# Expert stage of the PEER block: the vector engine's transposes of raw expert_u quarters run one quarter further ahead of the hi/lo split

A Trainium2 kernel in raw Bass, reviewed for correctness before it was run.

## The reference

~~~python
import jax
import jax.numpy as jnp
from jax import lax
import numpy as np
D_MODEL = 2048
BATCH = 1
SEQ = 512
DEPTH = 1
SB_HEADS = 16
SB_HEAD_DIM = 64
SB_WIDTH = SB_HEADS * SB_HEAD_DIM
SB_BLOCK = 128
RWKV_HEADS = 16
RWKV_HEAD_DIM = 64
RWKV_WIDTH = RWKV_HEADS * RWKV_HEAD_DIM
DECAY_LORA = 64
ICLR_LORA = 64
GATE_LORA = 160
N_SHIFT_MIX = 6
GN_EPS = 64e-5
IN_COLS = 3 * SB_WIDTH + 4 * RWKV_WIDTH + 2 * D_MODEL
IN_SPLITS = (SB_WIDTH, 2 * SB_WIDTH, 3 * SB_WIDTH,
             3 * SB_WIDTH + RWKV_WIDTH, 3 * SB_WIDTH + 2 * RWKV_WIDTH,
             3 * SB_WIDTH + 3 * RWKV_WIDTH, 3 * SB_WIDTH + 4 * RWKV_WIDTH,
             3 * SB_WIDTH + 4 * RWKV_WIDTH + D_MODEL)
PEER_HEADS = 8
PEER_TOPK = 16
N_KEYS = 128
N_EXPERTS = N_KEYS * N_KEYS
PEER_KEY_DIM = 256
PEER_CHUNK = 128
PLE_DIM = 256
LN_EPS = 1e-5
DEEPNORM_ALPHA = (2 * DEPTH) ** 0.25
DEEPNORM_BETA = (8 * DEPTH) ** -0.25
kernel_name = 'hybrid_stickbreak_rwkv7_peer_block'
def _layer_norm(x, g, b):
    xf = x.astype(jnp.float32)
    mu = jnp.mean(xf, axis=-1, keepdims=True)
    var = jnp.mean(jnp.square(xf - mu), axis=-1, keepdims=True)
    return ((xf - mu) * lax.rsqrt(var + LN_EPS) * g + b).astype(x.dtype)
def _shift_lerp(z, mu):
    prev = jnp.pad(z, ((0, 0), (1, 0), (0, 0)))[:, :-1]
    return z + (prev - z) * mu
def _stick_breaking_attention(q, k, v):
    b, t, h, dh = q.shape
    n_blocks = t // SB_BLOCK
    scale = dh ** -0.5
    q_blocks = q.reshape(b, n_blocks, SB_BLOCK, h, dh).transpose(1, 0, 3, 2, 4)
    k_t = k.transpose(0, 2, 1, 3)
    v_t = v.transpose(0, 2, 1, 3)
    key_pos = jnp.arange(t)
    starts = jnp.arange(n_blocks) * SB_BLOCK
    def block(args):
        q_blk, start = args
        z = jnp.einsum('bhqd,bhkd->bhqk', q_blk, k_t).astype(jnp.float32) * scale
        q_pos = start + jnp.arange(SB_BLOCK)
        causal = key_pos[None, :] < q_pos[:, None]
        log_keep = jnp.where(causal, jax.nn.log_sigmoid(-z), 0.0)
        log_later = lax.cumsum(log_keep, axis=3, reverse=True) - log_keep
        w = jnp.where(causal, jnp.exp(jax.nn.log_sigmoid(z) + log_later), 0.0)
        return jnp.einsum('bhqk,bhkd->bhqd', w.astype(v_t.dtype), v_t)
    out = lax.map(block, (q_blocks, starts))
    return out.transpose(1, 0, 3, 2, 4).reshape(b, t, h * dh)
def _rwkv7_scan(r, log_w, k, v, a_vec, b_vec):
    bsz, _, h, n = r.shape
    def step(state, inp):
        r_t, lw_t, k_t, v_t, a_t, b_t = inp
        sa = jnp.einsum('bhvk,bhk->bhv', state, a_t)
        state = (state * jnp.exp(lw_t)[:, :, None, :]
                 + sa[..., None] * b_t[:, :, None, :]
                 + v_t[..., None] * k_t[:, :, None, :])
        return state, jnp.einsum('bhvk,bhk->bhv', state, r_t)
    xs = tuple(z.astype(jnp.float32).transpose(1, 0, 2, 3) for z in (r, log_w, k, v, a_vec, b_vec))
    _, y = lax.scan(step, jnp.zeros((bsz, h, n, n), jnp.float32), xs)
    return y.transpose(1, 0, 2, 3)
def _rwkv7_time_mix(r_in, k_in, v_in, c_in, mu, w0, w_lora1, w_lora2, a0, a_lora1, a_lora2,
                    g_lora1, g_lora2, k_k, k_a, r_k, lnx_w, lnx_b):
    bsz, t, _ = r_in.shape
    def heads(z):
        return z.reshape(bsz, t, RWKV_HEADS, RWKV_HEAD_DIM)
    r = _shift_lerp(r_in, mu[0])
    k = _shift_lerp(k_in, mu[1])
    v = _shift_lerp(v_in, mu[2])
    xw = _shift_lerp(c_in, mu[3])
    xa = _shift_lerp(c_in, mu[4])
    xg = _shift_lerp(c_in, mu[5])
    w = -jax.nn.softplus(-(w0 + jnp.tanh(xw @ w_lora1) @ w_lora2)) - 0.5
    log_decay = -jnp.exp(w.astype(jnp.float32))
    a = jax.nn.sigmoid(a0 + (xa @ a_lora1) @ a_lora2)
    g = jax.nn.sigmoid(xg @ g_lora1) @ g_lora2
    kk = heads(k * k_k).astype(jnp.float32)
    kk = kk / jnp.maximum(jnp.sqrt(jnp.sum(kk * kk, axis=-1, keepdims=True)), 1e-12)
    k = k * (1.0 + (a - 1.0) * k_a)
    rh, kh, vh, ah = heads(r), heads(k), heads(v), heads(a)
    y = _rwkv7_scan(rh, heads(log_decay), kh, vh, -kk, kk * ah)
    mean = jnp.mean(y, axis=-1, keepdims=True)
    var = jnp.mean(jnp.square(y - mean), axis=-1, keepdims=True)
    y = ((y - mean) * lax.rsqrt(var + GN_EPS)).reshape(bsz, t, RWKV_WIDTH) * lnx_w + lnx_b
    bonus = jnp.sum(rh * kh * r_k, axis=-1, keepdims=True) * vh
    y = y.astype(r_in.dtype) + bonus.reshape(bsz, t, RWKV_WIDTH)
    return y * g
def _peer_ffn(x, w_q, sub_keys, expert_u, expert_v):
    bsz, t, d = x.shape
    q = (x @ w_q).reshape(bsz, t, PEER_HEADS, 2, PEER_KEY_DIM // 2)
    s = jnp.einsum('bthcd,cnd->bthcn', q, sub_keys).astype(jnp.float32)
    top_s, top_i = lax.top_k(s, PEER_TOPK)
    cand_s = top_s[..., 0, :, None] + top_s[..., 1, None, :]
    cand_i = top_i[..., 0, :, None] * N_KEYS + top_i[..., 1, None, :]
    cand_s = cand_s.reshape(bsz, t, PEER_HEADS, PEER_TOPK * PEER_TOPK)
    cand_i = cand_i.reshape(bsz, t, PEER_HEADS, PEER_TOPK * PEER_TOPK)
    best_s, best_pos = lax.top_k(cand_s, PEER_TOPK)
    expert_idx = jnp.take_along_axis(cand_i, best_pos, axis=-1)
    gate = jax.nn.softmax(best_s, axis=-1)
    n_chunks = (bsz * t) // PEER_CHUNK
    n_sel = PEER_HEADS * PEER_TOPK
    xs = x.reshape(n_chunks, PEER_CHUNK, d)
    idx = expert_idx.reshape(n_chunks, PEER_CHUNK, n_sel)
    gs = gate.reshape(n_chunks, PEER_CHUNK, n_sel).astype(x.dtype)
    def chunk(args):
        xc, ic, gc = args
        u = jnp.take(expert_u, ic, axis=0)
        act = jax.nn.gelu(jnp.einsum('cd,cjd->cj', xc, u), approximate=False) * gc
        return jnp.einsum('cj,cjd->cd', act, jnp.take(expert_v, ic, axis=0))
    return lax.map(chunk, (xs, idx, gs)).reshape(bsz, t, d)
def setup_inputs(seed: int = 0) -> dict:
    key = jax.random.key(seed)
    ks = jax.random.split(key, 32)
    f32 = jnp.float32
    L = DEPTH
    def nrm(k, shape, scale):
        return jax.random.normal(k, shape, f32) * scale
    return {
        'x': nrm(ks[0], (BATCH, SEQ, D_MODEL), 1.0),
        'p': nrm(ks[1], (DEPTH, BATCH, SEQ, PLE_DIM), 1.0),
        'w_in': nrm(ks[2], (L, D_MODEL, IN_COLS), D_MODEL ** -0.5),
        'rwkv_mu': jax.random.uniform(ks[3], (L, N_SHIFT_MIX, RWKV_WIDTH), f32),
        'rwkv_w0': jax.random.uniform(ks[4], (L, RWKV_WIDTH), f32, -2.0, 1.0),
        'rwkv_w_lora1': nrm(ks[5], (L, RWKV_WIDTH, DECAY_LORA), RWKV_WIDTH ** -0.5),
        'rwkv_w_lora2': nrm(ks[6], (L, DECAY_LORA, RWKV_WIDTH), 0.1 * DECAY_LORA ** -0.5),
        'rwkv_a0': nrm(ks[7], (L, RWKV_WIDTH), 0.1),
        'rwkv_a_lora1': nrm(ks[8], (L, RWKV_WIDTH, ICLR_LORA), RWKV_WIDTH ** -0.5),
        'rwkv_a_lora2': nrm(ks[9], (L, ICLR_LORA, RWKV_WIDTH), 0.5 * ICLR_LORA ** -0.5),
        'rwkv_g_lora1': nrm(ks[10], (L, RWKV_WIDTH, GATE_LORA), RWKV_WIDTH ** -0.5),
        'rwkv_g_lora2': nrm(ks[11], (L, GATE_LORA, RWKV_WIDTH), GATE_LORA ** -0.5),
        'rwkv_k_k': 0.85 + nrm(ks[12], (L, RWKV_WIDTH), 0.05),
        'rwkv_k_a': 1.0 + nrm(ks[13], (L, RWKV_WIDTH), 0.05),
        'rwkv_r_k': nrm(ks[14], (L, RWKV_HEADS, RWKV_HEAD_DIM), 0.1),
        'rwkv_lnx_w': 1.0 + nrm(ks[15], (L, RWKV_WIDTH), 0.02),
        'rwkv_lnx_b': nrm(ks[16], (L, RWKV_WIDTH), 0.02),
        'w_up_a': nrm(ks[17], (L, SB_WIDTH, D_MODEL), SB_WIDTH ** -0.5),
        'w_up_b': nrm(ks[18], (L, RWKV_WIDTH, D_MODEL), RWKV_WIDTH ** -0.5),
        'w_o': nrm(ks[19], (L, D_MODEL, D_MODEL), DEEPNORM_BETA * D_MODEL ** -0.5),
        'ln1_w': 1.0 + nrm(ks[20], (L, D_MODEL), 0.02),
        'ln1_b': nrm(ks[21], (L, D_MODEL), 0.02),
        'peer_w_q': nrm(ks[22], (L, D_MODEL, PEER_HEADS * PEER_KEY_DIM), D_MODEL ** -0.5),
        'peer_sub_keys': nrm(ks[23], (L, 2, N_KEYS, PEER_KEY_DIM // 2), (PEER_KEY_DIM // 2) ** -0.5),
        'peer_u': nrm(ks[24], (L, N_EXPERTS, D_MODEL), D_MODEL ** -0.5),
        'peer_v': nrm(ks[25], (L, N_EXPERTS, D_MODEL), DEEPNORM_BETA),
        'ple_w_gate': nrm(ks[26], (L, D_MODEL, D_MODEL), D_MODEL ** -0.5),
        'ple_w_proj': nrm(ks[27], (L, PLE_DIM, D_MODEL), DEEPNORM_BETA * PLE_DIM ** -0.5),
        'ln2_w': 1.0 + nrm(ks[28], (L, D_MODEL), 0.02),
        'ln2_b': nrm(ks[29], (L, D_MODEL), 0.02),
    }
def reference(x, p, w_in, rwkv_mu, rwkv_w0, rwkv_w_lora1, rwkv_w_lora2, rwkv_a0, rwkv_a_lora1,
              rwkv_a_lora2, rwkv_g_lora1, rwkv_g_lora2, rwkv_k_k, rwkv_k_a, rwkv_r_k, rwkv_lnx_w,
              rwkv_lnx_b, w_up_a, w_up_b, w_o, ln1_w, ln1_b, peer_w_q, peer_sub_keys, peer_u, peer_v,
              ple_w_gate, ple_w_proj, ln2_w, ln2_b):
    bsz, t, _ = x.shape
    for i in range(DEPTH):
        proj = x @ w_in[i]
        sb_q, sb_k, sb_v, rw_r, rw_k, rw_v, rw_c, gate_a, gate_b = jnp.split(proj, IN_SPLITS, axis=-1)
        y_a = _stick_breaking_attention(
            sb_q.reshape(bsz, t, SB_HEADS, SB_HEAD_DIM),
            sb_k.reshape(bsz, t, SB_HEADS, SB_HEAD_DIM),
            sb_v.reshape(bsz, t, SB_HEADS, SB_HEAD_DIM)) @ w_up_a[i]
        y_b = _rwkv7_time_mix(
            rw_r, rw_k, rw_v, rw_c, rwkv_mu[i], rwkv_w0[i], rwkv_w_lora1[i], rwkv_w_lora2[i],
            rwkv_a0[i], rwkv_a_lora1[i], rwkv_a_lora2[i], rwkv_g_lora1[i], rwkv_g_lora2[i],
            rwkv_k_k[i], rwkv_k_a[i], rwkv_r_k[i], rwkv_lnx_w[i], rwkv_lnx_b[i]) @ w_up_b[i]
        mixed = (jax.nn.sigmoid(gate_a) * y_a + jax.nn.sigmoid(gate_b) * y_b) @ w_o[i]
        x = _layer_norm(DEEPNORM_ALPHA * x + mixed, ln1_w[i], ln1_b[i])
        ffn = _peer_ffn(x, peer_w_q[i], peer_sub_keys[i], peer_u[i], peer_v[i])
        ple = jax.nn.sigmoid(x @ ple_w_gate[i]) * (p[i] @ ple_w_proj[i])
        x = _layer_norm(DEEPNORM_ALPHA * x + ffn + ple, ln2_w[i], ln2_b[i])
    return x
_drawn_inputs = setup_inputs
def setup_inputs(seed=0):
    import zlib
    import numpy as np
    out = dict(_drawn_inputs(seed))
    spreads = {}
    factors = {'rwkv_w_lora1': 4.77,
     'rwkv_w_lora2': 4.732,
     'rwkv_k_k': 4.881,
     'rwkv_lnx_w': 3.706,
     'rwkv_lnx_b': 4.149,
     'ln2_w': 2.735,
     'ln2_b': 2.851}
    for name, (base, spread) in spreads.items():
        noise = np.random.default_rng([zlib.crc32(name.encode()), seed]).standard_normal(out[name].shape)
        drawn = base * np.exp(spread * noise) if base else spread * noise
        out[name] = jnp.asarray(drawn.astype(out[name].dtype))
    for name, factor in factors.items():
        out[name] = (out[name] * factor).astype(out[name].dtype)
    return out
~~~

## The kernel before

This version passed the check below.

Parts that the change does not touch are left out, as marked.

~~~python
import itertools
import math
from contextlib import ExitStack
import concourse.bass as bass
from concourse import mybir
P = 128
T = 512
D = 2048
KT = D // P
NB = T // P
IN_COLS = 11264
F32 = mybir.dt.float32
F32R = mybir.dt.float32r
U32 = mybir.dt.uint32
ALU = mybir.AluOpType
ACT = mybir.ActivationFunctionType
AX = mybir.AxisListType.X
def semaphores(nc, ctx, prefix):
    made = []
    def sem(name):
        made.append(nc.alloc_semaphore(prefix + name))
        return made[-1]
# ... lines 23 to 67 left out
TURNED = IN_COLS // P
# ... lines 69 to 73 left out
def project_in(nc, x, w_in, proj_t, expert_u, turned_d):
    GW = 256
    NQ = IN_COLS // P
    Q = 4
# ... lines 78 to 80 left out
    with ExitStack() as ctx:
        sem = semaphores(nc, ctx, "a_")
        def sb(name, shape, dt=F32):
            return ctx.enter_context(nc.sbuf_tensor("a_" + name, shape, dt))
# ... lines 85 to 92 left out
        ps = ctx.enter_context(nc.psum_tensor("a_ps", [P, 8, T], F32))
# ... lines 94 to 217 left out
L = 64
NC = T // L
HD = 64
W = 1024
MB = W // P
H = W // HD
OFF_R = 3 * W
PARAMS = ["rwkv_w0", "rwkv_a0", "rwkv_k_k", "rwkv_k_a", "rwkv_r_k", "rwkv_lnx_w", "rwkv_lnx_b"]
DECAY = -math.exp(-0.5)
def rwkv_prepare(nc, proj_t, rwkv_mu, vecs, w_lora1, w_lora2, a_lora1, a_lora2, g_lora1, g_lora2,
# ... lines 228 to 230 left out
    with ExitStack() as ctx:
        def sb(name, shape, dt=F32):
            return ctx.enter_context(nc.sbuf_tensor("b_" + name, shape, dt))
# ... lines 234 to 266 left out
        ps = ctx.enter_context(nc.psum_tensor("b_ps", [P, 8, T], F32))
# ... lines 268 to 272 left out
        NV = 6 + len(PARAMS)
# ... lines 274 to 531 left out
def rwkv_scan(nc, ar_d, bk_t_d, g_d, v_d, decay_d, wt_d, y_d):
    with ExitStack() as ctx:
        def sb(name, shape, dt=F32):
            return ctx.enter_context(nc.sbuf_tensor("s_" + name, shape, dt))
# ... lines 536 to 546 left out
        ps = ctx.enter_context(nc.psum_tensor("s_ps", [P, 8, T], F32))
# ... lines 548 to 557 left out
        X, U, Y, S = (bank_pair(n) for n in range(4))
# ... lines 559 to 680 left out
NPAIR = MB
EXP_LN_SET = 6
def attention_and_inverse(nc, proj_t, at_d, g_d, wt_d):
# ... lines 684 to 686 left out
    TOTAL = sum(width)
    with ExitStack() as ctx:
        def sb(name, shape, dt=F32):
            return ctx.enter_context(nc.sbuf_tensor("d_" + name, shape, dt))
# ... lines 691 to 701 left out
        ps = ctx.enter_context(nc.psum_tensor("d_ps", [P, 8, T], F32))
# ... lines 703 to 889 left out
GN_EPS = 64e-5
LN_EPS = 1e-5
ALPHA = 2 ** 0.25
GATE_A, GATE_B = 7 * MB, 7 * MB + KT
def rwkv_finish(nc, y_d, cols_d, bonus_d, gate_d, yb2):
    with ExitStack() as ctx:
        def sb(name, shape, dt=F32):
            return ctx.enter_context(nc.sbuf_tensor("e_" + name, shape, dt))
# ... lines 898 to 906 left out
        ps = ctx.enter_context(nc.psum_tensor("e_ps", [P, 8, T], F32))
# ... lines 908 to 976 left out
def mix(nc, proj_t, at_d, yb2, w_up_a, w_up_b, mixed):
    GB, GW, G = 2, 256, D // 256
    UNITS = 2 * KT
    with ExitStack() as ctx:
        def sb(name, shape, dt=F32):
            return ctx.enter_context(nc.sbuf_tensor("m_" + name, shape, dt))
# ... lines 983 to 988 left out
        ps = ctx.enter_context(nc.psum_tensor("m_ps", [P, 8, T], F32))
# ... lines 990 to 1021 left out
        def _(pe):
            for v in range(UNITS):
                j, s = divmod(v, 2)
                pe.wait_ge(w_lo, v + 1)
                if j >= 4:
# ... lines 1027 to 1033 left out
        def part_of(eng, part, v):
            j, s = divmod(v, 2)
            g, b = divmod(j, GB)
            q = 2 * (g % 2) + s
            eng.wait_ge(raw_in[q], 16 * (g // 2 + 1))
# ... lines 1039 to 1065 left out
        def _(dve):
# ... lines 1067 to 1075 left out
            for j in range(KT):
# ... lines 1077 to 1079 left out
                if j >= 1:
                    lo_of(j - 1)
                g, b = divmod(j, GB)
                one, two = (gt[g % 2][:, s, b, :] for s in range(2))
                dve.wait_ge(opened, g + 1)
# ... lines 1085 to 1091 left out
class Norm:
    def __init__(self, nc, ctx, prefix, sem, early=False):
        self.rings = NB if early else 2
        self.early = early
        self.stats = [ctx.enter_context(nc.sbuf_tensor(f"{prefix}_stats{u}", [P, 4, 6], F32)) for u in range(self.rings)]
        self.mv = [ctx.enter_context(nc.sbuf_tensor(f"{prefix}_mv{u}", [P, 3], F32)) for u in range(self.rings)]
# ... lines 1098 to 1137 left out
def out_project(nc, mixed, w_o, x, ln_w, ln_b, x1_d):
    GW, G = 512, D // 512
    KQ = 4
    PIECES = G * (KT // KQ)
    with ExitStack() as ctx:
        def sb(name, shape, dt=F32):
            return ctx.enter_context(nc.sbuf_tensor("o_" + name, shape, dt))
# ... lines 1145 to 1151 left out
        ps = ctx.enter_context(nc.psum_tensor("o_ps", [P, 8, T], F32))
# ... lines 1153 to 1177 left out
        def _(pe):
            for q in range(PIECES):
                g, kq = divmod(q, KQ)
                pe.wait_ge(w_lo, q + 1)
                for n in range(NB):
# ... lines 1183 to 1264 left out
PH = 8
TOPK = 16
NKEY = 128
LEAST = -3.0e38
SEL = PH * TOPK
PD = 256
FETCH = P + P // 2
DENSE = T - FETCH
PAIR = P // 2
def route(nc, x2, w_q, sub_keys, p_in, w_gate, w_proj, x1_d, found, gates, fetch_idx, fetch_gates, base_d, xs_d):
    GW = 256
    NJ = 2 * PH
    CW, CG, KQ, KP = 512, D // 512, 4, PD // P
    PIECE = KT // KQ + 1
    NR = CG * PIECE
    with ExitStack() as ctx:
        def sb(name, shape, dt=F32):
            return ctx.enter_context(nc.sbuf_tensor("f_" + name, shape, dt))
# ... lines 1283 to 1306 left out
        ps = ctx.enter_context(nc.psum_tensor("f_ps", [P, 8, T], F32))
# ... lines 1308 to 1346 left out
        def piece_of(eng, part, r):
# ... lines 1348 to 1350 left out
            else:
                g, kq = divmod(r - 2, PIECE)
                if kq < PIECE - 2:
                    eng.wait_ge(piece_used, (PIECE - 2) * g + kq + 1)
# ... lines 1355 to 1383 left out
        def _(sp):
# ... lines 1385 to 1405 left out
            for r in range(NR):
                if r < 4:
                    sp.wait_ge(w_lo, NJ - 2 + 2 * (r // 2))
                else:
                    sp.wait_ge(g_lo, r - 3)
                g, kq = divmod(r, PIECE)
                sp.dma_start(raw_piece(r), pjv[g] if kq == PIECE - 1 else gv[g, kq]).then_inc(piece_in[r % 4], 16)
                if kq == PIECE - 1 and g >= 1:
# ... lines 1414 to 1424 left out
        def _(pe):
# ... lines 1426 to 1458 left out
            for r in range(NR):
                g, kq = divmod(r, PIECE)
                pe.wait_ge(g_lo, r + 1)
                for n in range(NB):
# ... lines 1463 to 1484 left out
        def _(act):
# ... lines 1486 to 1524 left out
            for r in range(2, NR):
                piece_of(act, "hi", r)
                g, kq = divmod(r, PIECE)
                if kq == 0 and g >= 1:
                    open_gates(g - 1)
# ... lines 1530 to 1617 left out
def gate_matrix(nc, found, gates, gate_d):
    QUAD = 4
    NQ = P // QUAD
    SKIP = (FETCH - P) // QUAD
    UNITS = DENSE // QUAD
    RING = 4
    with ExitStack() as ctx:
        def sb(name, shape, dt=F32):
            return ctx.enter_context(nc.sbuf_tensor("g_" + name, shape, dt))
# ... lines 1627 to 1634 left out
        ps = ctx.enter_context(nc.psum_tensor("g_ps", [P, 8, T], F32))
# ... lines 1636 to 1671 left out
        def _(act):
# ... lines 1673 to 1675 left out
            for u in range(UNITS):
                n, v = divmod(u + SKIP, NQ)
                act.wait_ge(made, u + 1)
                if n >= 2 and v == 0:
                    act.wait_ge(grid_stored[n % 2], 16 * (n // 2))
                act.copy(grid[n % 2][:, :, v * QUAD:(v + 1) * QUAD],
                         ps[:, 4 + u % RING, :].rearrange("p (i b) -> p b i", b=NKEY)).then_inc(grid_kept, 1)
        @block.vector
        def _(dve):
            dve.wait_ge(const, 3)
            dve.tensor_copy(iota_f[:, :], iota[:, :]).then_inc(named, 1)
            dve.wait_ge(named, 1)
            for u in range(UNITS):
                n, v = divmod(u + SKIP, NQ)
                dve.wait_ge(kept, n + 1)
                if u >= RING:
                    dve.wait_ge(made, u - RING + 1)
                for i in range(QUAD):
                    t = v * QUAD + i
                    first, second, gate = (by_choice[n][:, c, t:t + 1] for c in range(3))
                    dve.tensor_scalar(left[u % RING][:, i, :], iota_f[:, :], second, gate, ALU.is_equal, ALU.mult)
                    ins = dve.tensor_scalar(right[u % RING][:, i, :], iota_f[:, :], first, None, ALU.is_equal)
                ins.then_inc(ones_made, 1)
def experts(nc, x1_d, xs_d, gate_d, fetch_idx, fetch_gates, expert_u, turned_d, expert_v, yt, y_fetch):
    STEPS = NKEY
    GRP, Q = 4, 4
    GROUPS = STEPS // GRP
    CH = KT
    HB, YB = 2, 6
    AR, RR, VR, WR = 7, 4, 3, 3
    JOBS = SEL + PAIR
    with ExitStack() as ctx:
        def sb(name, shape, dt=F32):
            return ctx.enter_context(nc.sbuf_tensor("h_" + name, shape, dt))
        sem = semaphores(nc, ctx, "h_")
        xs = [sb(f"xs{p}", [P, KT, DENSE], F32R) for p in range(2)]
        u_raw = [sb(f"u_raw{r}", [P, D]) for r in range(2)]
        u_turn = [sb(f"u_turn{r}", [P, Q, P]) for r in range(2)]
        ut = [[sb(f"ut{p}{r}", [P, Q, P], F32R) for r in range(WR)] for p in range(2)]
        v_raw = [sb(f"v_raw{r}", [P, GRP, 2 * P]) for r in range(VR)]
        v = [[sb(f"v{p}{r}", [P, GRP, P], F32R) for r in range(WR)] for p in range(2)]
        a = [[sb(f"a{p}{r}", [P, DENSE], F32R) for r in range(AR)] for p in range(2)]
        gt = [sb(f"gt{r}", [P, DENSE]) for r in range(2)]
        hid = [sb(f"hid{r}", [P, DENSE]) for r in range(2)]
        rows = [sb(f"rows{r}", [P, D]) for r in range(RR)]
        x1 = [sb(f"x1_{n}", [P, D]) for n in ("first", "pair")]
        dots, acts = sb("dots", [P, JOBS]), sb("acts", [P, JOBS])
        ps = ctx.enter_context(nc.psum_tensor("h_ps", [P, 8, T], F32))
        xs_in, x1_in = sem("xs_in"), sem("x1_in")
        u_in = [sem(f"u_in{r}") for r in range(2)]
        v_in = [sem(f"v_in{r}") for r in range(VR)]
        gt_in = [sem(f"gt_in{r}") for r in range(2)]
        row_in = [sem(f"row_in{r}") for r in range(RR)]
        u_turned, u_hi, u_lo, h_used = sem("u_turned"), sem("u_hi"), sem("u_lo"), sem("h_used")
        gelu_done, a_gated, a_hi, a_lo = sem("gelu_done"), sem("a_gated"), sem("a_hi"), sem("a_lo")
        v_hi, v_lo, y_made, y_added = sem("v_hi"), sem("v_lo"), sem("y_made"), sem("y_added")
        cleared, row_used, dot_gelu, dot_act = sem("cleared"), sem("row_used"), sem("dot_gelu"), sem("dot_act")
        block = ctx.enter_context(nc.Block())
        uv = turn_view(expert_u)
        u_rows, v_rows = (z.rearrange("o e d -> (o e) d") for z in (expert_u, expert_v))
        vv = expert_v.rearrange("o (b g n) (h c) -> (o g) h n b c", b=GRP, n=P, c=2 * P)
        last = STEPS + GRP
        def block_of(s):
            return s % GRP * GROUPS + s // GRP
        def is_raw(s):
            return block_of(s) >= 88
        raw_before = [sum(is_raw(z) for z in range(s)) for s in range(STEPS + 1)]
        in_before = [sum(64 if is_raw(z) else 16 for z in range(s % 2, s + 1, 2)) for s in range(STEPS)]
        def job(j):
            pair = j % 3 == 2
            return int(pair), j // 3 if pair else j // 3 * 2 + j % 3
        def u_quarter(s, q):
            if is_raw(s):
                return u_turn[q % 2][:, :, :]
            return u_raw[s % 2][:, q * Q * P:(q + 1) * Q * P].rearrange("p (c e) -> p c e", e=P)
        def u_ready(eng, s, q):
            if is_raw(s):
                eng.wait_ge(u_turned, Q * raw_before[s] + q + 1)
            else:
                eng.wait_ge(u_in[s % 2], in_before[s])
        @block.sync
        def _(sp):
            def load_u(s):
                if s >= 2:
                    sp.wait_ge(u_lo, Q * (s - 1))
                b = block_of(s)
                if is_raw(s):
                    for z in range(4):
                        sp.dma_start(u_raw[s % 2][32 * z:32 * z + 32, :].rearrange("p (g f) -> p g f", g=4), uv[b, z])\
                          .then_inc(u_in[s % 2], 16)
                else:
                    sp.dma_start(u_raw[s % 2][:, :].rearrange("p (c e) -> p c e", e=P), turned_d[b])\
                      .then_inc(u_in[s % 2], 16)
            def load_gate(s):
                sp.dma_start(gt[s % 2][:, :], gate_d[block_of(s)]).then_inc(gt_in[s % 2], 16)
            def load_v(hv):
                s, h = divmod(hv, 2)
                sp.dma_start(v_raw[hv % VR][:, :, :], vv[s // GRP, 2 * (s % GRP) + h]).then_inc(v_in[hv % VR], 16)
            load_u(0)
            for h in range(2):
                sp.dma_start(xs[h][:, :, :].bitcast(F32), xs_d[h]).then_inc(xs_in, 16)
            load_u(1)
            sp.dma_start(x1[0][:, :], x1_d[0:P, :]).then_inc(x1_in, 16)
            for z in range(2):
                sp.dma_start(x1[1][z * PAIR:(z + 1) * PAIR, :], x1_d[P:FETCH, :]).then_inc(x1_in, 16)
            load_gate(0)
            load_gate(1)
            for hv in range(VR):
                load_v(hv)
            load_u(2)
            for s in range(last):
                if 2 <= s + 1 < STEPS:
                    sp.wait_ge(a_gated, s)
                    load_gate(s + 1)
                for h in range(2):
                    hv = 2 * (s - 3) + h + VR
                    if s >= 3 and hv < 2 * STEPS:
                        sp.wait_ge(v_lo, 2 * (hv - VR) + 2)
                        load_v(hv)
                    if h == 0 and s + 3 < STEPS:
                        load_u(s + 3)
        @block.tensor
        def _(pe):
            pe.wait_ge(xs_in, 32)
            for s in range(last):
                for q in range(Q):
                    if s < STEPS:
                        n = Q * s + q
                        pe.wait_ge(u_lo, n + 1)
                        if q == 0 and s >= HB:
                            pe.wait_ge(gelu_done, s - HB + 1)
                        for k in range(Q):
                            d = Q * q + k
                            mm = product(pe, ps[:, s % HB, 0:DENSE], [ut[h][n % WR][:, k, :] for h in range(2)],
                                         [z[:, d, :] for z in xs], d == 0, d == KT - 1)
                        mm.then_inc(h_used, 1)
                    if s >= GRP:
                        y = Q * (s - GRP) + q
                        pe.wait_ge(v_lo, y + 1)
                        if y >= YB:
                            pe.wait_ge(y_added, y - YB + 1)
                        for b in range(GRP):
                            e = s // GRP * GRP - GRP + b
                            if s % GRP == 0 and q == 0:
                                pe.wait_ge(a_lo, e + 1)
                            mm = product(pe, ps[:, HB + y % YB, 0:DENSE], [v[h][y % WR][:, b, :] for h in range(2)],
                                         [z[e % AR][:, :] for z in a], b == 0, b == GRP - 1)
                        mm.then_inc(y_made, 1)
        @block.scalar
        def _(act):
            def u_half(s, q):
                n = Q * s + q
                u_ready(act, s, q)
                if n >= WR:
                    act.wait_ge(h_used, n - WR + 1)
                split(nc.scalar, nc.vector, "hi", u_quarter(s, q), ut[0][n % WR][:, :, :], None, u_hi)
            def v_half(s, q):
                hv, y = 2 * s + q // 2, Q * s + q
                act.wait_ge(v_in[hv % VR], 16 * (hv // VR + 1))
                if y >= WR:
                    act.wait_ge(y_made, y - WR + 1)
                split(nc.scalar, nc.vector, "hi", v_raw[hv % VR][:, :, (q % 2) * P:(q % 2 + 1) * P],
                      v[0][y % WR][:, :, :], None, v_hi)
            def hidden(s):
                act.wait_ge(h_used, Q * s + Q)
                if s >= 2:
                    act.wait_ge(a_lo, s - 1)
                act.activation(hid[s % 2][:, :], ps[:, s % HB, 0:DENSE], ACT.Gelu).then_inc(gelu_done, 1)
            def hidden_half(s):
                act.wait_ge(a_gated, s + 1)
                if s >= AR:
                    act.wait_ge(y_made, Q * GRP * ((s - AR) // GRP + 1))
                split(nc.scalar, nc.vector, "hi", hid[s % 2][:, :], a[0][s % AR][:, :], None, a_hi)
            def choice(j):
                pair, c = job(j)
                act.wait_ge(row_used, 2 * j + 1)
                act.activation(acts[:, j:j + 1], dots[:, j:j + 1], ACT.Gelu).then_inc(dot_gelu, 1)
                act.wait_ge(dot_gelu, j + 1)
                act.activation(acts[:, j:j + 1], acts[:, j:j + 1], ACT.Copy, scale=fetch_gates[pair][:, c:c + 1])\
                   .then_inc(dot_act, 1)
            for q in range(WR):
                u_half(0, q)
            for s in range(last):
                for q in range(Q):
                    if q == 0 and 1 <= s <= STEPS:
                        hidden(s - 1)
                        hidden_half(s - 1)
                    t, z = divmod(Q * s + q + WR, Q)
                    if t < STEPS:
                        u_half(t, z)
                    t, z = divmod(Q * (s - GRP) + q + WR, Q)
                    if 0 <= t and t < STEPS and s >= GRP - 1:
                        v_half(t, z)
                    at = Q * s + q
                    if at % 8 in (1, 3, 6) and s < STEPS:
                        choice(at // 8 * 3 + (1, 3, 6).index(at % 8))
        @block.vector
        def _(dve):
            def turn_u(s, q):
                if not is_raw(s):
                    return
                dve.wait_ge(u_in[s % 2], in_before[s])
                n = Q * raw_before[s] + q
                if q >= 2:
                    dve.wait_ge(u_lo, Q * s + q - 1)
                elif s >= 1:
                    dve.wait_ge(u_lo, Q * s + q - 2)
                turn(dve, u_turn[q % 2][:, :, :], u_raw[s % 2][:, :].rearrange("p (g f) -> p g f", g=4), q)\
                    .then_inc(u_turned, 1)
            def u_rest(s, q):
                n = Q * s + q
                dve.wait_ge(u_hi, n + 1)
                split(nc.scalar, nc.vector, "lo", u_quarter(s, q), ut[0][n % WR][:, :, :], ut[1][n % WR][:, :, :], u_lo)
            def gate_hidden(s):
                dve.wait_ge(gelu_done, s + 1)
                dve.wait_ge(gt_in[s % 2], 16 * (s // 2 + 1))
                dve.tensor_tensor(hid[s % 2][:, :], hid[s % 2][:, :], gt[s % 2][:, :], ALU.mult).then_inc(a_gated, 1)
            def hidden_rest(s):
                dve.wait_ge(a_hi, s + 1)
                split(nc.scalar, nc.vector, "lo", hid[s % 2][:, :], a[0][s % AR][:, :], a[1][s % AR][:, :], a_lo)
            def add(y):
                dve.wait_ge(y_made, y + 1)
                d = y % CH
                out, made = yt[:, d, :], ps[:, HB + y % YB, 0:DENSE]
                if y < CH:
                    dve.tensor_copy(out, made).then_inc(y_added, 1)
                else:
                    dve.tensor_tensor(out, out, made, ALU.add).then_inc(y_added, 1)
            def dot(j):
                r = 2 * j
                dve.wait_ge(row_in[r % RR], 16 * (r // RR + 1))
                dve.tensor_tensor_reduce(rows[r % RR][:, :], rows[r % RR][:, :], x1[job(j)[0]][:, :], 1.0, 0.0, ALU.mult,
                                         ALU.add, dots[:, j:j + 1]).then_inc(row_used, 1)
            def take(j):
                r = 2 * j + 1
                y = y_fetch[job(j)[0]]
                dve.wait_ge(row_in[r % RR], 16 * (r // RR + 1))
                dve.wait_ge(dot_act, j + 1)
                dve.wait_ge(row_used, r)
                dve.scalar_tensor_tensor(y[:, :], rows[r % RR][:, :], acts[:, j:j + 1], y[:, :],
                                         ALU.mult, ALU.add).then_inc(row_used, 1)
            for q in range(WR):
                turn_u(0, q)
                u_rest(0, q)
            for y in y_fetch:
                dve.memset(y[:, :], 0.0).then_inc(cleared, 1)
            dve.wait_ge(cleared, 2)
            dve.wait_ge(x1_in, 48)
            for s in range(last):
                for q in range(Q):
                    if q == 0 and 1 <= s <= STEPS:
                        gate_hidden(s - 1)
                    t, z = divmod(Q * s + q + WR, Q)
                    if t < STEPS:
                        turn_u(t, z)
                    if q == 0 and 1 <= s <= STEPS:
                        hidden_rest(s - 1)
                    if s >= GRP and Q * (s - GRP) + q >= 1:
                        add(Q * (s - GRP) + q - 1)
                    if t < STEPS:
                        u_rest(t, z)
                    if s < STEPS:
                        m, at = divmod(Q * s + q, 8)
                        if at in (2, 4, 7):
                            take(3 * m + (2, 4, 7).index(at))
                        if at in (0, 2, 5):
                            dot(3 * m + (0, 2, 5).index(at))
            add(Q * STEPS - 1)
            dve.wait_ge(y_added, Q * STEPS)
            dve.wait_ge(row_used, 2 * JOBS)
        @block.gpsimd
        def _(pool):
            def v_rest(s, q):
                hv, y = 2 * s + q // 2, Q * s + q
                pool.wait_ge(v_hi, y + 1)
                split(nc.scalar, nc.gpsimd, "lo", v_raw[hv % VR][:, :, (q % 2) * P:(q % 2 + 1) * P],
                      v[0][y % WR][:, :, :], v[1][y % WR][:, :, :], v_lo)
            def fetch(r):
                if r >= 2 * JOBS:
                    return
                if r >= RR:
                    pool.wait_ge(row_used, r - RR + 1)
                pair, c = job(r // 2)
                pool.indirect_dma_start(rows[r % RR][:, :], None, v_rows if r % 2 else u_rows,
                                        bass.IndirectOffsetOnAxis(ap=fetch_idx[pair][:, c:c + 1], axis=0))\
                    .then_inc(row_in[r % RR], 16)
            for r in range(RR - 1):
                fetch(r)
            for s in range(last):
                for q in range(Q):
                    t, z = divmod(Q * (s - GRP) + q + WR, Q)
                    if 0 <= t and t < STEPS and s >= GRP - 1:
                        v_rest(t, z)
                    m, at = divmod(Q * s + q, 8)
                    if at in (0, 2, 3, 4, 5, 7):
                        fetch(6 * m + (0, 2, 3, 4, 5, 7).index(at) + RR - 1)
def finish(nc, yt, y_first, y_pair, base_d, ln_w, ln_b, out_d):
    with ExitStack() as ctx:
        def sb(name, shape, dt=F32):
            return ctx.enter_context(nc.sbuf_tensor("r_" + name, shape, dt))
        sem = semaphores(nc, ctx, "r_")
        ident = sb("ident", [P, P])
        both = sb("both", [P, PAIR])
        base = [sb(f"base{n}", [P, D]) for n in range(NB)]
        gain, shift = sb("gain", [P, D]), sb("shift", [P, D])
        norm = Norm(nc, ctx, "r", sem)
        ps = ctx.enter_context(nc.psum_tensor("r_ps", [P, 8, T], F32))
        const, ln_in, turned, summed, stored = (sem(n) for n in ("const", "ln_in", "turned", "summed", "stored"))
        base_in = [sem(f"base_in{n}") for n in range(NB)]
        block = ctx.enter_context(nc.Block())
        @block.gpsimd
        def _(pool):
            c = Setup(pool, const)
            c.identity(ident)
            c.fill(both[:, :], 0.0)
            for first in (0, PAIR):
                c.keep(both[:, :], ALU.not_equal, [[-1, PAIR]], 1, 1.0, base=-first)
            assert c.n == 5
        @block.sync
        def _(sp):
            for n in range(NB):
                sp.dma_start(base[n][:, :], base_d[n * P:(n + 1) * P, :]).then_inc(base_in[n], 16)
                if n == 0:
                    sp.dma_start(gain[:, :], ln_w.partition_broadcast(P)).then_inc(ln_in, 16)
                    sp.dma_start(shift[:, :], ln_b.partition_broadcast(P)).then_inc(ln_in, 16)
            for n in range(NB):
                sp.wait_ge(norm.steps.sem, norm.steps.at(n, "shift"))
                sp.dma_start(out_d[0, n * P:(n + 1) * P, :], base[n][:, :]).then_inc(stored, 16)
            sp.wait_ge(stored, 16 * NB)
        @block.tensor
        def _(pe):
            pe.wait_ge(const, 5)
            for n in range(1, NB):
                for g in range(4):
                    j = 4 * (n - 1) + g
                    if j >= 8:
                        pe.wait_ge(summed, j - 6)
                    first = FETCH - P if n == 1 else 0
                    t = n * P - FETCH
                    if first:
                        pe.matmul(ps[0:first, j % 8, :], both[:, :], y_pair[:, T * g:T * (g + 1)], start=True, stop=True)
                    for i in range(4):
                        here, made = yt[:, 4 * g + i, t + first:t + P], ps[first:P, j % 8, i * P:(i + 1) * P]
                        if first:
                            tr = pe.matmul(made, here, ident[:, :], start=True, stop=True)
                        else:
                            tr = pe.transpose(made, here, ident[:, :])
                    tr.then_inc(turned, 1)
        @block.scalar
        def _(act):
            for n in range(NB):
                norm.scalar(act, n, base[n][:, :])
        @block.vector
        def _(dve):
            for n in range(NB):
                dve.wait_ge(base_in[n], 16)
                if n == 0:
                    dve.tensor_tensor(base[0][:, :], base[0][:, :], y_first[:, :], ALU.add).then_inc(summed, 1)
                else:
                    for g in range(4):
                        j = 4 * (n - 1) + g
                        c = slice(T * g, T * (g + 1))
                        dve.wait_ge(turned, j + 1)
                        dve.tensor_tensor(base[n][:, c], base[n][:, c], ps[:, j % 8, :], ALU.add).then_inc(summed, 1)
                dve.wait_ge(summed, 4 * n + 1)
                if n == 0:
                    dve.wait_ge(ln_in, 32)
                norm.vector(dve, n, base[n][:, :], gain[:, :], shift[:, :])
def build(nc, a, out):
    def dram(name, shape):
        return nc.dram_tensor(name, shape, F32, kind="Internal").ap()
    proj_t = dram("proj_t", [IN_COLS, T])
    ar_d, bk_t_d = dram("ar_d", [NC, P, MB, 2 * L]), dram("bk_t_d", [NC, P, MB, P])
    g_d, v_d = dram("g_d", [NC, P, H, 2 * L]), dram("v_d", [NC, L, MB, P])
    bonus_d, gate_d = dram("bonus_d", [MB, P, T]), dram("gate_d", [MB, P, T])
    cols_d, decay_d = dram("cols_d", [P, 6 + len(PARAMS), MB]), dram("decay_d", [P, MB, NC])
    wt_d, y_d, at_d = dram("wt_d", [NC, L, H, L]), dram("y_d", [T, W]), dram("at_d", [MB, P, T])
    x1_d, base_d = dram("x1_d", [T, D]), dram("base_d", [T, D])
    xs_d, sums_d = dram("xs_d", [2, P, KT, DENSE]), dram("sums_d", [NKEY, NKEY, DENSE])
    turned_d = dram("turned_d", [TURNED, P, KT, P])
    vecs = [a[n].rearrange("o (m e) j -> (o m) (e j)", e=2) if n == "rwkv_r_k" else
            a[n].rearrange("o (m p) -> (o m) p", p=P) for n in PARAMS]
    project_in(nc, a["x"], a["w_in"], proj_t, a["peer_u"], turned_d)
    rwkv_prepare(nc, proj_t, a["rwkv_mu"], vecs, a["rwkv_w_lora1"], a["rwkv_w_lora2"], a["rwkv_a_lora1"],
                 a["rwkv_a_lora2"], a["rwkv_g_lora1"], a["rwkv_g_lora2"],
                 ar_d, bk_t_d, g_d, v_d, bonus_d, gate_d, cols_d, decay_d)
    attention_and_inverse(nc, proj_t, at_d, g_d, wt_d)
    rwkv_scan(nc, ar_d, bk_t_d, g_d, v_d, decay_d, wt_d, y_d)
    with ExitStack() as ctx:
        widths = (("first", SEL), ("pair", PAIR))
        fetch_idx = [ctx.enter_context(nc.sbuf_tensor(f"idx_{n}", [P, c], U32)) for n, c in widths]
        fetch_gates = [ctx.enter_context(nc.sbuf_tensor(f"gates_{n}", [P, c], F32)) for n, c in widths]
        with ExitStack() as ctx_choice:
            found = [ctx_choice.enter_context(nc.sbuf_tensor(f"found{i}", [P, NB, SEL], F32)) for i in range(2)]
            gates = ctx_choice.enter_context(nc.sbuf_tensor("gates", [P, NB, SEL], F32))
            with ExitStack() as ctx_mixed:
                with ExitStack() as ctx_yb:
                    yb2 = [ctx_yb.enter_context(nc.sbuf_tensor(f"yb_{p}", [P, MB, T], F32R, side="right"))
                           for p in ("hi", "lo")]
                    rwkv_finish(nc, y_d, cols_d, bonus_d, gate_d, yb2)
                    mixed = [ctx_mixed.enter_context(nc.sbuf_tensor(f"mixed_{p}", [P, KT, T], F32R))
                             for p in ("hi", "lo")]
                    mix(nc, proj_t, at_d, yb2, a["w_up_a"], a["w_up_b"], mixed)
                out_project(nc, mixed, a["w_o"], a["x"], a["ln1_w"], a["ln1_b"], x1_d)
                route(nc, mixed, a["peer_w_q"], a["peer_sub_keys"], a["p"], a["ple_w_gate"], a["ple_w_proj"], x1_d,
                      found, gates, fetch_idx, fetch_gates, base_d, xs_d)
            gate_matrix(nc, found, gates, sums_d)
        yt = ctx.enter_context(nc.sbuf_tensor("yt", [P, KT, DENSE], F32))
        y_fetch = [ctx.enter_context(nc.sbuf_tensor(f"y_{n}", [P, D], F32)) for n, _ in widths]
        experts(nc, x1_d, xs_d, sums_d, fetch_idx, fetch_gates, a["peer_u"], turned_d, a["peer_v"], yt, y_fetch)
        finish(nc, yt, *y_fetch, base_d, a["ln2_w"], a["ln2_b"], out)
INPUTS = ["x", "p", "w_in", "rwkv_mu", "rwkv_w0", "rwkv_w_lora1", "rwkv_w_lora2", "rwkv_a0", "rwkv_a_lora1",
          "rwkv_a_lora2", "rwkv_g_lora1", "rwkv_g_lora2", "rwkv_k_k", "rwkv_k_a", "rwkv_r_k", "rwkv_lnx_w",
          "rwkv_lnx_b", "w_up_a", "w_up_b", "w_o", "ln1_w", "ln1_b", "peer_w_q", "peer_sub_keys", "peer_u",
          "peer_v", "ple_w_gate", "ple_w_proj", "ln2_w", "ln2_b"]
def kernel(**inputs):
    import numpy as np
    import concourse.bacc as bacc
    from concourse.bass_utils import run_bass_kernel_spmd
    nc = bacc.Bacc("TRN2", target_bir_lowering=False, num_devices=1)
    arrays, a = {}, {}
    for name in INPUTS:
        arrays[f"in_{name}"] = np.ascontiguousarray(inputs[name])
        a[name] = nc.dram_tensor(f"in_{name}", arrays[f"in_{name}"].shape, F32, kind="ExternalInput").ap()
    out = nc.dram_tensor("out", (1, T, D), F32, kind="ExternalOutput").ap()
    build(nc, a, out)
    return run_bass_kernel_spmd(nc, [arrays], core_ids=[0]).results[0]["out"]
~~~

## The change

For blocks whose `expert_u` rows were not turned beforehand, the vector engine transposes each quarter into the two-slot `u_turn` ring before the scalar engine makes the high half and the vector engine makes the low half. The change issues `turn_u` one quarter ahead of `u_rest`, so that a turned quarter is already waiting when the scalar engine reaches `u_half`. The prologue turns quarter 0 first and then quarter `q + 1` before the rest of quarter `q`, and the main loop uses `WR + 1` for the turn and `WR` for the rest. An unused local is dropped.

~~~diff
--- before.py
+++ after.py
@@ -1874,9 +1874,8 @@
             def turn_u(s, q):
                 if not is_raw(s):
                     return
                 dve.wait_ge(u_in[s % 2], in_before[s])
-                n = Q * raw_before[s] + q
                 if q >= 2:
                     dve.wait_ge(u_lo, Q * s + q - 1)
                 elif s >= 1:
                     dve.wait_ge(u_lo, Q * s + q - 2)
@@ -1913,10 +1912,11 @@
                 dve.wait_ge(dot_act, j + 1)
                 dve.wait_ge(row_used, r)
                 dve.scalar_tensor_tensor(y[:, :], rows[r % RR][:, :], acts[:, j:j + 1], y[:, :],
                                          ALU.mult, ALU.add).then_inc(row_used, 1)
+            turn_u(0, 0)
             for q in range(WR):
-                turn_u(0, q)
+                turn_u(0, q + 1)
                 u_rest(0, q)
             for y in y_fetch:
                 dve.memset(y[:, :], 0.0).then_inc(cleared, 1)
             dve.wait_ge(cleared, 2)
@@ -1924,15 +1924,16 @@
             for s in range(last):
                 for q in range(Q):
                     if q == 0 and 1 <= s <= STEPS:
                         gate_hidden(s - 1)
-                    t, z = divmod(Q * s + q + WR, Q)
+                    t, z = divmod(Q * s + q + WR + 1, Q)
                     if t < STEPS:
                         turn_u(t, z)
                     if q == 0 and 1 <= s <= STEPS:
                         hidden_rest(s - 1)
                     if s >= GRP and Q * (s - GRP) + q >= 1:
                         add(Q * (s - GRP) + q - 1)
+                    t, z = divmod(Q * s + q + WR, Q)
                     if t < STEPS:
                         u_rest(t, z)
                     if s < STEPS:
                         m, at = divmod(Q * s + q, 8)
~~~

## The check

The check is the build for the chip, then a run in the instruction-level simulator with its race detector on. The run must end, and the outputs must be finite and agree with the reference within bounds. The ways it can end:

A. it passes
B. a data race: two accesses to the same memory (SBUF, PSUM or DRAM) that nothing orders, a PSUM bank conflict among them
C. a semaphore race: a wait that different increments can meet, or an increment or clear that is not ordered with a wait and can change what the wait sees
D. deadlock or hang: instructions wait on each other for ever, whether the build finds the cycle, the simulator stops, or the run times out
E. NaN or inf turns up in an output or on the way
F. wrong values: finite, but they differ from the reference by more than the check allows
G. a read of memory that was never written or still holds another tile's data, or an access out of bounds
H. the build refuses the kernel: no space, an operand or instruction that the hardware rules do not allow, or a check of the builder such as low-precision accumulation
I. the chip stops the program with an error

## The review, before the run

Let n = Q*s + q. In the old order DVE issued `u_rest(n-1)`, `turn_u(n)`, `u_rest(n)`. Now it issues `u_rest(n-2)`, `turn_u(n)`, `u_rest(n-1)`. Everything depends on whether the two-slot `u_turn` ring is still protected.

**Coverage.** The prologue calls `turn_u` for n = 0..3, all no-ops because step 0 is not raw. Slot 0 of the main loop starts at n = 4, so no quarter is skipped or repeated. `t, z` is recomputed before `u_rest`, and both uses keep `t < STEPS`. The `u_turned` counts in `u_ready` are unchanged. Safe.

**Deadlock.** `turn_u(S,0)` now sits in DVE slot 4S-4.
- It waits for `u_in`, so SP must issue `load_u(S)` at its step S-3.
- That load needs `u_lo >= 4(S-1)`, and DVE has already issued rests through 4S-2.
- SP must first pass `a_gated >= S-3`, which is long done. It must also pass `v_lo >= 4S-22`, made by Pool in slot 4S-10.
- The self-waits on `u_lo` name only rests already issued.

No cycle appears.

**u_raw.** `load_u(s)` waits for `u_lo >= Q*(s-1)`. Each raw rest follows `u_hi`, which follows `u_turned`, so the turns have finished reading the slot. Safe.

**ACT's read of u_turn.** `u_rest(n-2)` waited for `u_hi >= n-1` before `turn_u(n)` is issued, so ACT has finished with the slot. Safe. The reads of freshly turned data are ordered through `u_turned` and `u_hi`.

**DVE's own read of u_turn.** `u_rest(n-2)` reads `u_turn[q % 2]` and `turn_u(n)` overwrites it. Completion of `u_rest(n-2)` is `u_lo >= n-1`.
- For q >= 2, `dve.wait_ge(u_lo, Q * s + q - 1)` is exactly that.
- For q < 2, `dve.wait_ge(u_lo, Q * s + q - 2)` is one short and proves only `u_rest(n-3)`.

This matters only when step s-1 is raw too. `block_of(s) >= 88` holds for every s%4 == 3, and for s%4 == 2 from s = 98. The adjacent raw pairs are therefore (98,99), (102,103), up to (126,127).

Take (99,0), n = 396. The last reader of `u_turn[0]` is quarter 394 = (98,2), whose completion makes `u_lo` 395. The wait asks for 394. The rest of 394 is issued in slot 391 and the turn of 396 in slot 392. Only `take` and `gate_hidden(97)` lie between them.
- `take`'s waits concern rows and earlier dots.
- `gate_hidden(97)` waits for a gelu that needs `h_used >= 392`, which implies only `u_lo >= 392`.

Neither covers quarter 394. For (99,1), n = 397, the reader is quarter 395 (count 396), but the wait is 395.

The old order hid the short count. `u_rest(n-1)` waited for `u_hi(n-1)`, hence for `turn_u(n-1)`, which DVE issued after `u_rest(n-2)`. That chain ended before `turn_u(n)`. The change puts `turn_u(n)` ahead of `u_rest(n-1)`, so the chain is gone.

What remains is queue order on one engine. The Trainium skill's "VectorE: DVE Perf Modes" page says the drain between vector operations does not make a same-engine read-after-write safe. This hazard is write-after-read, which is physically milder. The kernel does put self-waits on its vector dependencies, including the q >= 2 branch for this same hazard. Whether the detector accepts program order alone for a write after a read is the open point.

**Numerics.** With in-order streaming the values would be unchanged. Shapes, dtypes and space are the same, and no PSUM access moves to a new bank.

The least trusted place is the `elif s >= 1` wait in `turn_u`.

A 0.41, B 0.51, C 0.01, D 0.03, E 0.005, F 0.02, G 0.01, H 0.005, I 0.00.

Forecast: B

## The result

The version failed with a data race.

~~~text
RaceCondition: Single-core race (core 0)
WRITE(h_u_turn0) without proper synchronization with prior op READ(h_u_turn0) which is DVE instruction #3888, but this WRITE is only synchronized with DVE instructions through #3885.
Prior Instruction I-34567 : DVE TensorTensor wait:S[h_u_hi]>=395 out=[dt.float32r@h_ut11_set:[[512, 128], [1, 512]]] in=[dt.float32@h_u_turn0_set:[[512, 128], [1, 512]], dt.float32@h_ut01_set:[[512, 128], [1, 512]]] op=AluOpType.subtract  update:S[h_u_lo]++1
Current Instruction I-34577 : DVE StreamTranspose wait:S[h_u_lo]>=394 out=[dt.float32@h_u_turn0_set:[[512, 128], [32, 4], [128, 4], [1, 32]]] in=[dt.float32@h_u_raw1_set:[[2048, 128], [512, 4], [1, 128]]]  update:S[h_u_turned]++1
~~~

## The repair

A later version passed the same check. Against the failing version:

~~~diff
--- before.py
+++ after.py
@@ -1869,22 +1869,20 @@
                     at = Q * s + q
                     if at % 8 in (1, 3, 6) and s < STEPS:
                         choice(at // 8 * 3 + (1, 3, 6).index(at % 8))
         @block.vector
         def _(dve):
             def turn_u(s, q):
                 if not is_raw(s):
                     return
                 dve.wait_ge(u_in[s % 2], in_before[s])
-                if q >= 2:
+                if Q * s + q >= 2:
                     dve.wait_ge(u_lo, Q * s + q - 1)
-                elif s >= 1:
-                    dve.wait_ge(u_lo, Q * s + q - 2)
                 turn(dve, u_turn[q % 2][:, :, :], u_raw[s % 2][:, :].rearrange("p (g f) -> p g f", g=4), q)\
                     .then_inc(u_turned, 1)
             def u_rest(s, q):
                 n = Q * s + q
                 dve.wait_ge(u_hi, n + 1)
                 split(nc.scalar, nc.vector, "lo", u_quarter(s, q), ut[0][n % WR][:, :, :], ut[1][n % WR][:, :, :], u_lo)
             def gate_hidden(s):
                 dve.wait_ge(gelu_done, s + 1)
                 dve.wait_ge(gt_in[s % 2], 16 * (s // 2 + 1))
~~~

## Why

**The fault.** `turn_u` overwrites one slot of the two-slot `u_turn` ring while the vector engine's own earlier read of that slot is not known to be complete. The line is `dve.wait_ge(u_lo, Q * s + q - 2)` in the `elif s >= 1` branch. The change made it matter by issuing `turn_u` one quarter ahead of `u_rest`.

Let n = Q*s + q. `u_turn[q % 2]` was last used by quarter n-2 when that quarter is raw. Its last reader is `u_rest(n-2)`, whose completion brings `u_lo` to n-1. The `q >= 2` branch waits for n-1. The `elif` branch waits for n-2, which proves only `u_rest(n-3)`.

This bites only when two consecutive steps are raw. `block_of(98)` is 2*32 + 24 = 88 and `block_of(99)` is 3*32 + 24 = 120. Steps 98 and 99 are the first such pair.

**The message.** The prior read waits `S[h_u_hi]>=395`, so n + 1 = 395 and it is the rest of quarter 394, which is (98, 2). The write waits `S[h_u_lo]>=394`. On the `elif` branch that gives n = 396, which is (99, 0). Other operands agree: 394 % 3 = 1 gives `ut11`, step 99 reads `u_raw1`, and both touch `u_turn0`.

The numbers fit too. `u_lo >= 394` means that the rest of 393 is done. After it, the new order issues `turn_u` of 395, one `add`, and the rest of 394. Leaving out the waits, that is three instructions, the distance from #3885 to #3888.

Between the rest of 394 and the turn of 396 the code has a `take` and `gate_hidden(97)`. The waits in these do not reach the rest of 394. `gate_hidden(97)` needs `gelu_done >= 98`, which rests on `h_used >= 392` and so on `u_lo >= 392`.

**Why the old order passed.** It issued `u_rest(394)`, `turn_u(395)`, `u_rest(395)`, `turn_u(396)`. `u_rest(395)` waits for the high half of 395, and the scalar engine makes that only after `u_turned` counts the turn of 395. That turn was issued after `u_rest(394)`. The message speaks of being synchronized "through" an instruction number, so knowing a later vector instruction done appears to cover the earlier ones. The short wait was thus hidden. With `turn_u(396)` moved ahead of `u_rest(395)`, that chain no longer precedes it.

Quarter (99, 1) has the same shortage: its wait asks for 395 and quarter 395 completes at 396. The run stopped at the first report, so this one is by reading only.

**The repair.** The condition becomes `Q * s + q >= 2`, so every quarter with a possible earlier reader waits for `Q * s + q - 1`. The `elif` branch and its short count go. For n = 396 the wait is 395, exactly the completion of the rest of 394. The wait names only rests already issued, so it adds no cycle, and the later version passed. It adds a true ordering edge between the read and the write, so it cures the missing order. Quarters 0 and 1 have no earlier user, which is why the test starts at 2. The one-quarter lead is kept. Removing the unused local `n` had no part in it.

**Not settled.** No run isolates whether the transferred values would have been wrong without the wait. That the later pairs, (102, 103) to (126, 127), would also be reported is not run.

## On a chip

Harm on a chip is not shown and looks unlikely here: both instructions are on the vector engine, the read comes first, and a `take` and a `gate_hidden` lie between them in the code. The Trainium skill's "VectorE: DVE Perf Modes" page reports stale data between two instructions of one engine only for a read after a write, and says that one intervening vector op removes it. For a write by one instruction after a read by an earlier one it gives no measurement, so the judgement is an inference from the code and that page.

## The review in hindsight

The review was right, down to the quarter, the slot and both semaphore counts. The deciding step was to work out the completion count of the last reader for each branch: "whose completion makes `u_lo` 395. The wait asks for 394." It also limited the case to adjacent raw steps by evaluating `block_of`, and explained what had covered the short count in the old order.

It left A at 0.41 because "Whether the detector accepts program order alone for a write after a read is the open point." The message settles that: program order on one engine was not accepted. The code already leaned this way. The `q >= 2` branch spends a self-wait on the same ring for the same hazard, and `take` waits on `row_used` before updating an accumulator that only the vector engine writes, although the order needed there includes a read after a write.

## What to carry to other kernels

When a producer is moved one step earlier over a ring, recompute every reuse wait as "the count that the last reader's completion gives", for each engine that reads the slot, for every branch of the wait and across step boundaries. A wait that was one short can have been covered by another chain of semaphores that the move removes. The simulator's race detector did not take program order on the vector engine as ordering a write after a read, so check that two such instructions of one engine have between them an explicit drain or a wait that covers the reader's completion, directly or through a chain as in the old order.
